# First-phase rebalancing of the hybrid attention/conv/PEER block: a deeper weight prefetch, on-chip broadcast of c, adaLN columns moved to GpSimd and ScalarE, and conv work ahead of V

A Trainium2 kernel in Tile, reviewed for correctness before it was run.

## The reference

~~~python
import jax, jax.numpy as jnp
from jax import lax
import numpy as np
D_MODEL = 1024
BATCH = 1
SEQ = 256
DEPTH = 1
D_MIX = D_MODEL
ATTN_HEADS = 8
HEAD_DIM = 64
D_ATTN = ATTN_HEADS * HEAD_DIM
CONV_GROUPS = 8
D_CONV = D_MIX - D_ATTN
CONV_WIDTH = 3
IDX_HEADS = 8
IDX_DIM = 64
MAX_TOPK = 256
Q_BLOCK = 128
PEER_HEADS = 8
PEER_KEYS = 128
PEER_EXPERTS = PEER_KEYS * PEER_KEYS
PEER_HALF = 128
PEER_QDIM = 2 * PEER_HALF
PEER_TOPK = 16
EPS = 1e-6
SPLITS = [D_ATTN, D_ATTN, D_ATTN, D_CONV, D_CONV, D_CONV, IDX_HEADS * IDX_DIM, IDX_DIM, IDX_HEADS]
D_IN = sum(SPLITS)
kernel_name = "hybrid_dsa_shortconv_peer_block"
def rms_norm(x, w):
    xf = x.astype(jnp.float32)
    y = xf * lax.rsqrt(jnp.mean(xf * xf, axis=-1, keepdims=True) + EPS)
    return (y * w.astype(jnp.float32)).astype(x.dtype)
def _gather_rows(t, idx):
    return jax.vmap(lambda tb, ib: tb[ib])(t, idx)
def dsa_attention(q, k, v, iq, ik, iw):
    B, L = q.shape[0], q.shape[1]
    topk = min(MAX_TOPK, L // 4)
    n_blocks = L // Q_BLOCK
    s_pos = jnp.arange(L)
    att_scale = HEAD_DIM ** -0.5
    idx_scale = (IDX_DIM ** -0.5) * (IDX_HEADS ** -0.5)
    def block_fn(blk):
        start = blk * Q_BLOCK
        qb = lax.dynamic_slice_in_dim(q, start, Q_BLOCK, axis=1)
        iqb = lax.dynamic_slice_in_dim(iq, start, Q_BLOCK, axis=1)
        iwb = lax.dynamic_slice_in_dim(iw, start, Q_BLOCK, axis=1)
        t_pos = start + jnp.arange(Q_BLOCK)
        rel = jax.nn.relu(jnp.einsum('bqhd,bsd->bqhs', iqb, ik).astype(jnp.float32))
        score = jnp.einsum('bqhs,bqh->bqs', rel, iwb.astype(jnp.float32)) * idx_scale
        causal = s_pos[None, None, :] <= t_pos[None, :, None]
        score = jnp.where(causal, score, -jnp.inf)
        _, sel = lax.top_k(score, topk)
        k_sel = _gather_rows(k, sel)
        v_sel = _gather_rows(v, sel)
        logits = jnp.einsum('bqhd,bqkhd->bhqk', qb, k_sel).astype(jnp.float32) * att_scale
        valid = (sel <= t_pos[None, :, None])[:, None, :, :]
        logits = jnp.where(valid, logits, -jnp.inf)
        p = jax.nn.softmax(logits, axis=-1).astype(v.dtype)
        o = jnp.einsum('bhqk,bqkhd->bqhd', p, v_sel)
        return o.reshape(B, Q_BLOCK, ATTN_HEADS * HEAD_DIM)
    out = lax.map(block_fn, jnp.arange(n_blocks))
    return out.transpose(1, 0, 2, 3).reshape(B, L, ATTN_HEADS * HEAD_DIM)
def short_conv(b_gate, c_gate, xc, conv_w, conv_b):
    L = xc.shape[1]
    u = c_gate * xc
    up = jnp.pad(u, ((0, 0), (CONV_WIDTH - 1, 0), (0, 0)))
    y = conv_b
    for j in range(CONV_WIDTH):
        y = y + conv_w[j] * up[:, j:j + L]
    return b_gate * y
def peer_ffn(h, peer_wq, peer_subkeys, peer_u, peer_v):
    B, L, D = h.shape
    n_blocks = L // Q_BLOCK
    hb_all = h.reshape(B, n_blocks, Q_BLOCK, D).transpose(1, 0, 2, 3)
    def block_fn(hb):
        q = (hb @ peer_wq).reshape(B, Q_BLOCK, PEER_HEADS, 2, PEER_HALF)
        s = jnp.einsum('bqhpd,hpnd->bqhpn', q, peer_subkeys).astype(jnp.float32)
        vals, idx = lax.top_k(s, PEER_TOPK)
        combo = vals[..., 0, :, None] + vals[..., 1, None, :]
        ids = idx[..., 0, :, None] * PEER_KEYS + idx[..., 1, None, :]
        combo = combo.reshape(B, Q_BLOCK, PEER_HEADS, PEER_TOPK * PEER_TOPK)
        ids = ids.reshape(B, Q_BLOCK, PEER_HEADS, PEER_TOPK * PEER_TOPK)
        top_s, pos = lax.top_k(combo, PEER_TOPK)
        expert = jnp.take_along_axis(ids, pos, axis=-1)
        g = jax.nn.softmax(top_s, axis=-1).astype(hb.dtype)
        u_sel = peer_u[expert]
        a = jax.nn.gelu(jnp.einsum('bqhkd,bqd->bqhk', u_sel, hb))
        v_sel = peer_v[expert]
        return jnp.einsum('bqhk,bqhkd->bqd', g * a, v_sel)
    out = lax.map(block_fn, hb_all)
    return out.transpose(1, 0, 2, 3).reshape(B, L, D)
def setup_inputs(seed: int = 0) -> dict:
    key = jax.random.key(seed)
    ks = jax.random.split(key, 20)
    f32 = jnp.float32
    nrm = lambda k, shape, s: jax.random.normal(k, shape, f32) * s
    return {
        "x": nrm(ks[0], (BATCH, SEQ, D_MODEL), 1.0),
        "c": nrm(ks[1], (BATCH, D_MODEL), 1.0),
        "norm1_w": 1.0 + nrm(ks[2], (D_MODEL,), 0.02),
        "norm2_w": 1.0 + nrm(ks[3], (D_MODEL,), 0.02),
        "w_ada": nrm(ks[4], (D_MODEL, 6 * D_MODEL), D_MODEL ** -0.5),
        "b_ada": nrm(ks[5], (6 * D_MODEL,), 0.02),
        "w_in": nrm(ks[6], (D_MODEL, D_IN), D_MODEL ** -0.5),
        "q_norm_w": 1.0 + nrm(ks[7], (HEAD_DIM,), 0.02),
        "k_norm_w": 1.0 + nrm(ks[8], (HEAD_DIM,), 0.02),
        "conv_w": nrm(ks[9], (CONV_WIDTH, D_CONV), CONV_WIDTH ** -0.5),
        "conv_b": nrm(ks[10], (D_CONV,), 0.01),
        "attn_out_norm_w": 1.0 + nrm(ks[11], (D_ATTN,), 0.02),
        "conv_out_norm_w": 1.0 + nrm(ks[12], (D_CONV,), 0.02),
        "w_out": nrm(ks[13], (D_MIX, D_MODEL), D_MIX ** -0.5),
        "peer_wq": nrm(ks[14], (D_MODEL, PEER_HEADS * PEER_QDIM), D_MODEL ** -0.5),
        "peer_subkeys": nrm(ks[15], (PEER_HEADS, 2, PEER_KEYS, PEER_HALF), PEER_HALF ** -0.5),
        "peer_u": nrm(ks[16], (PEER_EXPERTS, D_MODEL), D_MODEL ** -0.5),
        "peer_v": nrm(ks[17], (PEER_EXPERTS, D_MODEL), PEER_HEADS ** -0.5),
    }
def reference(x, c, norm1_w, norm2_w, w_ada, b_ada, w_in, q_norm_w, k_norm_w,
              conv_w, conv_b, attn_out_norm_w, conv_out_norm_w, w_out,
              peer_wq, peer_subkeys, peer_u, peer_v):
    B, L, _ = x.shape
    mod = jax.nn.silu(c) @ w_ada + b_ada
    shift1, scale1, gate1, shift2, scale2, gate2 = [m[:, None, :] for m in jnp.split(mod, 6, axis=-1)]
    for _ in range(DEPTH):
        h = rms_norm(x, norm1_w) * (1.0 + scale1) + shift1
        proj = h @ w_in
        offs = np.cumsum(SPLITS)[:-1].tolist()
        q, k, v, cb, cc, cx, iq, ik, iw = jnp.split(proj, offs, axis=-1)
        q = rms_norm(q.reshape(B, L, ATTN_HEADS, HEAD_DIM), q_norm_w)
        k = rms_norm(k.reshape(B, L, ATTN_HEADS, HEAD_DIM), k_norm_w)
        v = v.reshape(B, L, ATTN_HEADS, HEAD_DIM)
        iq = iq.reshape(B, L, IDX_HEADS, IDX_DIM)
        y_attn = dsa_attention(q, k, v, iq, ik, iw)
        y_conv = short_conv(cb, cc, cx, conv_w, conv_b)
        y_mix = jnp.concatenate([rms_norm(y_attn, attn_out_norm_w),
                                 rms_norm(y_conv, conv_out_norm_w)], axis=-1)
        x = x + gate1 * (y_mix @ w_out)
        h2 = rms_norm(x, norm2_w) * (1.0 + scale2) + shift2
        x = x + gate2 * peer_ffn(h2, peer_wq, peer_subkeys, peer_u, peer_v)
    return x
_drawn_inputs = setup_inputs
def setup_inputs(seed=0):
    import zlib
    import numpy as np
    out = dict(_drawn_inputs(seed))
    spreads = {}
    factors = {'norm2_w': 10.736,
     'q_norm_w': 8.0,
     'k_norm_w': 8.0,
     'conv_b': 8.0,
     'attn_out_norm_w': 12.183,
     'conv_out_norm_w': 13.36}
    for name, (base, spread) in spreads.items():
        noise = np.random.default_rng([zlib.crc32(name.encode()), seed]).standard_normal(out[name].shape)
        drawn = base * np.exp(spread * noise) if base else spread * noise
        out[name] = __import__('jax').numpy.asarray(drawn.astype(out[name].dtype))
    for name, factor in factors.items():
        out[name] = (out[name] * factor).astype(out[name].dtype)
    return out
~~~

## The kernel before

This version passed the check below.

~~~python
from contextlib import ExitStack
import numpy as np
import concourse.bass as bass
import concourse.tile as tile
from concourse import mybir
F32 = mybir.dt.float32
F32R = mybir.dt.float32r
I32 = mybir.dt.int32
U32 = mybir.dt.uint32
AF = mybir.ActivationFunctionType
OP = mybir.AluOpType
AX = mybir.AxisListType
PSUM = bass.MemoryType.PSUM
D = 1024
L = 256
KD = D // 128
NT = L // 128
H = 8
HD = 64
EPS = 1e-6
NEG = -3.4028234663852886e38
HID = -1.0e30
IDX_TOPK = 64
IDX_SCALE = (64 ** -0.5) * (8 ** -0.5)
ATT_SCALE = HD ** -0.5
NJ = 128
PAIRS = [16 // (a + 1) for a in range(16)]
NC2 = sum(PAIRS)
GT = 4
AHEAD = 2
NF = 8
FULL = (6, 9, 12, 15, 20)
ADA_AFTER = {4: 2, **{n: 1 for n in range(23) if n != 4}}
MIX = [("c", 0), ("c", 1), ("c", 2), ("v", 0), ("v", 1), ("c", 3)]
STARTS = (0, 6, 7)
LATE = 6
PACE = {}
WARM = (20, 18)
BUDGET1 = 1.4
BUDGET = 1.38
J0 = 64
def layout(a):
    o = {}
    o["x"] = a["x"][0]
    o["ct"] = a["c"][0].reshape(KD, 128).T
    o["c_row"] = a["c"].reshape(1, D)
    w_ada = a["w_ada"].reshape(KD, 128, 6, D)
    o["w_gate"] = w_ada.transpose(2, 0, 1, 3)[[2, 5]]
    w_mod = a["w_ada"].reshape(D, 6, KD, 128).transpose(1, 2, 3, 0)
    o["w_mod"] = w_mod[[1, 0, 4, 3]]
    b_ada = a["b_ada"].reshape(6, D)
    o["b_gate"] = b_ada[[2, 5]]
    cols = [b_ada[1], b_ada[0], b_ada[4], b_ada[3], a["norm1_w"], a["norm2_w"]]
    o["cols"] = np.stack(cols).reshape(6, KD, 128).transpose(2, 0, 1)
    w = a["w_in"].reshape(KD, 128, -1)
    q, k, v, cb, cc, cx, iq = (w[:, :, i * 512:(i + 1) * 512] for i in range(7))
    ik = w[:, :, 3584:3648]
    iw = w[:, :, 3648:3656]
    def stat(z):
        n = z.shape[2] // 128
        return z.reshape(KD, 128, n, 128).transpose(2, 1, 0, 3)
    first = np.concatenate([stat(np.concatenate([ik] + [iw] * 8, axis=2)), stat(iq), stat(q)])
    o["w_first"] = first[:NF].transpose(2, 1, 0, 3)
    o["w_q3"] = first[NF:]
    o["w_c"] = np.stack([stat(cc), stat(cx), stat(cb)], axis=1)
    kv = np.stack([k, v])
    o["w_kv"] = kv.reshape(2, 2, 4, 128, 2, 256).transpose(0, 4, 1, 3, 2, 5)
    o["aow"] = a["attn_out_norm_w"].reshape(1, 512)
    o["qk_w"] = np.stack([np.tile(a["q_norm_w"], 2), np.tile(a["k_norm_w"], 2)], axis=1)
    o["conv"] = np.stack([a["conv_w"][0], a["conv_w"][1], a["conv_w"][2], a["conv_b"],
                          a["conv_out_norm_w"]]).reshape(5, 4, 128).transpose(2, 1, 0)
    o["w_out"] = a["w_out"].reshape(KD, 128, D)
    o["wq"] = stat(a["peer_wq"].reshape(KD, 128, 2048))
    o["sk"] = a["peer_subkeys"].reshape(16, 128, 128).transpose(2, 0, 1)
    o["pu"] = a["peer_u"].reshape(128, 128, KD, 128).transpose(1, 3, 2, 0)
    o["pv"] = a["peer_v"].reshape(128, 128, D).transpose(1, 0, 2)
    return {n: np.ascontiguousarray(z) for n, z in o.items()}
def flat(ap):
    return ap.rearrange("p a b -> p (a b)")
def body(tc, i, out):
    nc = tc.nc
    ctx = ExitStack()
    def pool(name, bufs=1, **kw):
        return ctx.enter_context(tc.tile_pool(name=name, bufs=bufs, **kw))
    keep = pool("keep")
    raws = pool("raws", 3)
    his = pool("his", 3)
    los = pool("los", 3)
    p_acc = pool("p_acc", 4, space=PSUM)
    p_mm = pool("p_mm", 2, space=PSUM)
    p_g = pool("p_g", 2, space=PSUM)
    raw_pools = [raws]
    turn = [0]
    count = [-1]
    def load(src):
        turn[0] += 1
        raw = raw_pools[turn[0] % len(raw_pools)].tile([128, D], F32, name="raw")
        nc.sync.dma_start(out=raw, in_=src)
        return raw
    def split(hi, lo, src):
        nc.scalar.copy(hi, src)
        nc.vector.tensor_tensor(lo, src, hi.bitcast(F32), op=OP.subtract)
    def mm3(ps, a, b, first, last):
        nc.tensor.matmul(ps, a[0], b[0], start=first, stop=False)
        nc.tensor.matmul(ps, a[0], b[1], start=False, stop=False)
        nc.tensor.matmul(ps, a[1], b[0], start=False, stop=last)
    def warm(n):
        ps = p_g.tile([128, 128], F32, name="pg")
        for _ in range(n):
            nc.tensor.matmul(ps, ones, ones, start=True, stop=True)
    queue = []
    loaded = []
    ahead = []
    def pump(depth):
        while queue and len(loaded) < depth:
            src, use = queue.pop(0)
            loaded.append((load(src), use))
    def advance():
        pump(1)
        raw, use = loaded.pop(0)
        if use is not None:
            use(raw)
            return
        count[0] += 1
        if count[0] in FULL:
            ahead.append((raw,))
            return
        hi = his.tile([128, D], F32R, name="hi")
        lo = los.tile([128, D], F32R, name="lo")
        split(hi, lo, raw)
        ahead.append((hi, lo))
    def fill(n=AHEAD, depth=1):
        while (queue or loaded) and len(ahead) < n:
            pump(depth)
            advance()
        pump(depth)
    def take():
        fill(1)
        return ahead.pop(0)
    ct = keep.tile([128, KD], F32, name="ct")
    nc.sync.dma_start(out=ct, in_=i["ct"])
    ones = keep.tile([128, 128], F32, name="ones")
    nc.vector.memset(ones, 1.0)
    iota = keep.tile([128, 128], F32, name="iota")
    nc.gpsimd.iota(iota, pattern=[[1, 128]], base=0, channel_multiplier=0,
                   allow_small_or_imprecise_dtypes=True)
    ident = keep.tile([128, 128], F32, name="ident")
    nc.gpsimd.affine_select(out=ident, in_=ones, pattern=[[-1, 128]], compare_op=OP.is_equal,
                            fill=0.0, base=0, channel_multiplier=1)
    eps = keep.tile([128, 1], F32, name="eps")
    nc.vector.memset(eps, EPS)
    sc = keep.tile([128, KD], F32, name="sc")
    xs = keep.tile([128, NT, D], F32, name="xs")
    gate2 = keep.tile([128, D], F32, name="gate2")
    h2h = keep.tile([128, KD, L], F32R, name="h2h")
    h2l = keep.tile([128, KD, L], F32R, name="h2l")
    p1 = ExitStack()
    p1.enter_context(tc.manual_schedule())
    def pool1(name, bufs=1, **kw):
        return p1.enter_context(tc.tile_pool(name=name, bufs=bufs, **kw))
    raws1 = pool1("raws1", 3)
    a1 = pool1("a1")
    wk = pool1("wk", 2)
    w1 = pool1("w1")
    raw_pools.append(raws1)
    def rstd(dst, ssq, n):
        nc.scalar.activation(out=dst, in_=ssq, func=AF.Sqrt, scale=1.0 / n, bias=eps)
        nc.vector.reciprocal(dst, dst)
    cr = a1.tile([128, D], F32, name="cr")
    nc.sync.dma_start(out=cr, in_=i["c_row"].broadcast_to([128, D]))
    nc.scalar.activation(out=cr, in_=cr, func=AF.Silu)
    nc.scalar.activation(out=sc, in_=ct, func=AF.Silu)
    for tb in range(NT):
        nc.sync.dma_start(out=xs[:, tb], in_=i["x"][tb * 128:(tb + 1) * 128])
    cols = a1.tile([128, 6, KD], F32, name="cols")
    nc.gpsimd.dma_start(out=cols, in_=i["cols"])
    gate1 = a1.tile([128, D], F32, name="gate1")
    nc.gpsimd.memset(gate1, 0.0)
    nc.gpsimd.dma_start(out=gate1[0:1], in_=i["b_gate"][0:1])
    qkw2 = a1.tile([128, 2], F32, name="qkw2")
    nc.gpsimd.dma_start(out=qkw2, in_=i["qk_w"])
    cw = a1.tile([128, 4, 5], F32, name="cw")
    nc.gpsimd.dma_start(out=cw, in_=i["conv"])
    aow = a1.tile([128, 512], F32, name="aow")
    nc.gpsimd.dma_start(out=aow, in_=i["aow"].broadcast_to([128, 512]))
    mc = a1.tile([128, 4, KD], F32, name="mc")
    def mod_col(m, k):
        def use(raw):
            nc.vector.tensor_tensor_reduce(out=raw, in0=raw, in1=cr, scale=1.0, scalar=0.0,
                                           op0=OP.mult, op1=OP.add, accum_out=mc[:, m, k:k + 1])
        return use
    def add_row(acc, k):
        def use(raw):
            nc.vector.scalar_tensor_tensor(acc, raw, sc[:, k:k + 1], acc, op0=OP.mult, op1=OP.add)
        return use
    def ready_cols(m, s):
        nc.vector.scalar_tensor_tensor(mc[:, m, s], mc[:, m, s], 1.0, cols[:, m, s], op0=OP.add, op1=OP.add)
        nc.vector.tensor_tensor(mc[:, m, s], mc[:, m, s], cols[:, 4 + m // 2, s], op=OP.mult)
        nc.vector.tensor_tensor(mc[:, m + 1, s], mc[:, m + 1, s], cols[:, m + 1, s], op=OP.add)
    side = []
    xr = a1.tile([128, NT], F32, name="xr")
    ss2 = a1.tile([128, NT, 2], F32, name="ss2")
    h1 = [a1.tile([128, KD, L], F32R, name=n) for n in ("h1h", "h1l")]
    hT = a1.tile([128, KD, L], F32, name="hT")
    def normed(tb):
        nc.vector.tensor_tensor(xr[:, tb:tb + 1], ss2[:, tb, 0:1], ss2[:, tb, 1:2], op=OP.add)
        rstd(xr[:, tb:tb + 1], xr[:, tb:tb + 1], D)
        dg = wk.tile([128, 128], F32, name="dg")
        nc.vector.tensor_scalar(dg, ident, xr[:, tb:tb + 1], None, op0=OP.mult)
        return dg
    def sumsq(tb, g):
        s = slice(g * 512, (g + 1) * 512)
        jk = wk.tile([128, 512], F32, name="jk")
        nc.scalar.activation(out=jk, in_=xs[:, tb, s], func=AF.Square, accum_out=ss2[:, tb, g:g + 1])
    def transposed(pt, tb, g, dg):
        for k in range(4):
            c = (g * 4 + k) * 128
            nc.tensor.matmul(pt[:, k], xs[:, tb, c:c + 128], dg, start=True, stop=True)
    pf = [p_acc.tile([128, 2, L], F32, name="acc") for _ in range(NF // 2)]
    def low(k):
        nc.vector.tensor_tensor(h1[1][:, k], hT[:, k], h1[0][:, k].bitcast(F32), op=OP.subtract)
    def chunk(k):
        def use(raw):
            ready_cols(0, slice(k, k + 1))
            v = hT[:, k]
            nc.scalar.activation(out=v, in_=v, func=AF.Identity, scale=mc[:, 0, k:k + 1], bias=mc[:, 1, k:k + 1])
            nc.scalar.copy(h1[0][:, k], v)
            for n in range(NF):
                nc.tensor.matmul(pf[n // 2][:, n % 2], raw[:, n * 128:n * 128 + 128], v,
                                 start=k == 0 and n % 2 == 0, stop=k == KD - 1 and n % 2 == 1)
            if k:
                low(k - 1)
        return use
    W = [(i["w_kv"][0, u, kh].rearrange("p k c -> p (k c)"), None) for u in range(2) for kh in range(2)]
    W += [(i["w_q3"][0].rearrange("p k c -> p (k c)"), None)]
    for z, n in MIX:
        if z == "c":
            W += [(i["w_c"][n, z].rearrange("p k c -> p (k c)"), None) for z in range(3)]
        else:
            W += [(i["w_kv"][1, n, kh].rearrange("p k c -> p (k c)"), None) for kh in range(2)]
    W += [(i["w_out"][n], None) for n in range(KD)]
    W += [(i["wq"][hp].rearrange("p k c -> p (k c)"), None) for hp in range(16)]
    W += [(i["pu"][j].rearrange("p k c -> p (k c)"), None) for j in range(NJ)]
    ada = [(i["w_gate"][0, k], add_row(gate1, k)) for k in range(KD)]
    ada += [(i["w_mod"][m, k], mod_col(m, k)) for m in (2, 3) for k in range(KD)]
    for k in range(KD):
        queue.append((i["w_mod"][0, k], mod_col(0, k)))
        queue.append((i["w_mod"][1, k], mod_col(1, k)))
        queue.append((i["w_first"][k].rearrange("p n c -> p (n c)"), chunk(k)))
    for n, w in enumerate(W):
        queue.append(w)
        for _ in range(ADA_AFTER.get(n, 0)):
            queue.append(ada.pop(0))
    assert not ada
    for j in range(NJ):
        if j >= 16 and j % 8 == 0 and j < 80:
            k = (j - 16) // 8
            queue.append((i["w_gate"][1, k], add_row(gate2, k)))
        queue.append((i["pv"][j], None))
    pump(6)
    for tb in range(NT):
        for g in range(2):
            sumsq(tb, g)
    advance()
    dgs = [normed(tb) for tb in range(NT)]
    for tb in range(NT):
        for g in range(2):
            pt = p_mm.tile([128, 4, 128], F32, name="mm")
            transposed(pt, tb, g, dgs[tb])
            nc.scalar.copy(hT[:, g * 4:g * 4 + 4, tb * 128:tb * 128 + 128], pt)
    for n in range(1, 3 * KD):
        pump(6)
        advance()
    low(KD - 1)
    fill(AHEAD, 6)
    wa = pool1("wa", 2)
    a2 = pool1("a2")
    iqT = a1.tile([128, 4, L], F32, name="iqT")
    ikT = a1.tile([128, L], F32, name="ikT")
    iwT = a1.tile([128, L], F32, name="iwT")
    iwt = a1.tile([128, NT, 8], F32, name="iwt")
    kn = a1.tile([128, NT, 512], F32, name="kn")
    vt = a1.tile([128, NT, 512], F32, name="vt")
    kT = a1.tile([128, 4, L], F32, name="kT")
    qT = a1.tile([128, 4, L], F32, name="qT")
    ssk = a1.tile([128, NT, H], F32, name="ssk")
    rk = a1.tile([128, NT, H], F32, name="rk")
    rq = a1.tile([128, NT, H], F32, name="rq")
    qkw = a1.tile([128, 1], F32, name="qkw")
    nc.vector.tensor_scalar(qkw, qkw2[:, 0:1], qkw2[:, 1:2], ATT_SCALE, op0=OP.mult, op1=OP.mult)
    blk = a1.tile([128, 2], F32, name="blk")
    nc.vector.memset(blk, 0.0)
    nc.vector.memset(blk[0:64, 0:1], 1.0)
    nc.vector.memset(blk[64:128, 1:2], 1.0)
    ymh = a1.tile([128, KD, L], F32R, name="ymh")
    yml = a1.tile([128, KD, L], F32R, name="yml")
    yc = a1.tile([128, 4, L], F32, name="yc")
    rc = a1.tile([128, L], F32, name="rc")
    ysq = kn.rearrange("p t (n c) -> p (t n) c", c=L)
    SS = [128 * (tb + 1) for tb in range(NT)]
    TS = [slice(tb * 128, tb * 128 + 128) for tb in range(NT)]
    isc = [a1.tile([128, SS[tb]], F32, name=f"isc{tb}") for tb in range(NT)]
    mb = [a1.tile([128, SS[tb]], F32, name=f"mb{tb}") for tb in range(NT)]
    state = {}
    done = set()
    def four(k):
        pp = (p_g, p_mm)[(k // 2) % 2]
        return pp, ("pg", "mm")[(k // 2) % 2]
    def indexer():
        ps = p_mm.tile([128, NT, 8], F32, name="mm")
        for tb in range(NT):
            nc.tensor.matmul(ps[:, tb], iwT[64:72, TS[tb]], ident[64:72, 64:72], start=True, stop=True)
        nc.vector.tensor_scalar(iwt, ps, IDX_SCALE, None, op0=OP.mult)
        yield 1
        prev = []
        for hp in range(5):
            cur = []
            if hp < 4:
                n = 0
                for h in (2 * hp, 2 * hp + 1):
                    for tb in range(NT):
                        p = slice((h % 2) * 64, (h % 2) * 64 + 64)
                        pp, tag = four(n)
                        n += 1
                        sp = pp.tile([128, SS[tb]], F32, name=tag)
                        nc.tensor.matmul(sp, iqT[p, hp, TS[tb]], ikT[p, :SS[tb]], start=True, stop=True)
                        cur.append((h, tb, sp))
            nxt = []
            for h, tb, sp in cur:
                rl = wk.tile([128, SS[tb]], F32, name=f"rl{tb}")
                nc.scalar.activation(out=rl, in_=sp, func=AF.Relu)
                nxt.append((h, tb, rl))
            for h, tb, rl in prev:
                if h == 0:
                    nc.vector.tensor_scalar(isc[tb], rl, iwt[:, tb, h:h + 1], None, op0=OP.mult)
                else:
                    nc.vector.scalar_tensor_tensor(isc[tb], rl, iwt[:, tb, h:h + 1], isc[tb],
                                                   op0=OP.mult, op1=OP.add)
            prev = nxt
            yield 1
        for tb in range(NT):
            nc.gpsimd.affine_select(out=isc[tb], in_=isc[tb], pattern=[[-1, SS[tb]]], compare_op=OP.is_ge,
                                    fill=NEG, base=tb * 128, channel_multiplier=1)
        yield 1
        mx = [a1.tile([128, 8], F32, name=f"mx{tb}") for tb in range(NT)]
        work = [a1.tile([128, SS[tb]], F32, name=f"work{tb}") for tb in range(NT)]
        cur = isc
        for r in range(IDX_TOPK // 8):
            for tb in range(NT):
                nc.vector.max(out=mx[tb], in_=cur[tb])
            for tb in range(NT):
                nc.vector.match_replace(out=work[tb], in_to_replace=mx[tb], in_values=cur[tb], imm_value=NEG)
            cur = work
            if r % 3:
                yield 1
        for tb in range(NT):
            nc.vector.tensor_tensor(mb[tb], work[tb], isc[tb], op=OP.is_equal)
        for tb in range(NT):
            nc.vector.tensor_scalar(mb[tb], mb[tb], HID, None, op0=OP.mult)
        state["mask"] = True
        yield 1
    def knorm():
        rstd(rk, ssk, HD)
        for tb in range(NT):
            kv = kn[:, tb].rearrange("p (h d) -> p h d", d=64)
            nc.vector.tensor_tensor(kv, kv, rk[:, tb, :, None].to_broadcast([128, H, HD]), op=OP.mult)
        yield 1
        for tb in range(NT):
            pt = p_mm.tile([128, 4, 128], F32, name="mm")
            for n in range(4):
                nc.tensor.transpose(pt[:, n], kn[:, tb, n * 128:n * 128 + 128], ident)
            nc.scalar.activation(out=kT[:, :, TS[tb]], in_=pt, func=AF.Copy, scale=qkw)
        state["k"] = True
        yield 1
    sq4 = vt.rearrange("p t (n c) -> p (t n) c", c=L)
    def qnorm():
        pq = p_mm.tile([128, NT, H], F32, name="mm")
        for n in range(4):
            for tb in range(NT):
                nc.tensor.matmul(pq[:, tb, 2 * n:2 * n + 2], sq4[:, n, TS[tb]], blk, start=True, stop=True)
        rstd(rq, pq, HD)
        yield 1
    mxs = a1.tile([128, NT, H], F32, name="mxs")
    rs = a1.tile([128, NT, H], F32, name="rs")
    ssa = a1.tile([128, NT], F32, name="ssa")
    ra = a1.tile([128, NT], F32, name="ra")
    nm = a1.tile([128, NT, H], F32, name="nm")
    yas = {}
    def attend(tb):
        S, t = SS[tb], TS[tb]
        ml = a2.tile([128, H, S], F32, name=f"ml{tb}")
        for g in range(2):
            for n in range(4):
                h = g * 4 + n
                p = slice((h % 2) * 64, (h % 2) * 64 + 64)
                pp, tag = four(n)
                sp = pp.tile([128, S], F32, name=tag)
                nc.tensor.matmul(sp, qT[p, h // 2, t], kT[p, h // 2, :S], start=True, stop=True)
                nc.vector.tensor_tensor_reduce(out=ml[:, h], in0=sp, in1=mb[tb], scale=1.0, scalar=NEG,
                                               op0=OP.add, op1=OP.max, accum_out=mxs[:, tb, h:h + 1])
            yield 1
        nc.vector.scalar_tensor_tensor(nm[:, tb], mxs[:, tb], -1.0, rq[:, tb], op0=OP.mult, op1=OP.mult)
        for h in range(H):
            nc.scalar.activation(out=ml[:, h], in_=ml[:, h], func=AF.Exp, scale=rq[:, tb, h:h + 1],
                                 bias=nm[:, tb, h:h + 1], accum_out=rs[:, tb, h:h + 1])
            if h % 2:
                yield 1
        nc.vector.reciprocal(rs[:, tb], rs[:, tb])
        pts = []
        for g in range(2):
            for sb in range(tb + 1):
                pt = p_mm.tile([128, 4, 128], F32, name="mm")
                for n in range(4):
                    nc.tensor.transpose(pt[:, n], ml[:, g * 4 + n, sb * 128:sb * 128 + 128], ident)
                sT = wa.tile([128, 4, 128], F32, name=f"sT{tb}{sb}")
                nc.scalar.copy(sT, pt)
                pts.append(sT)
            yield 1
        while not state.get("v"):
            yield 1
        po = p_g.tile([128, H, HD], F32, name="pg")
        for h in range(H):
            for sb in range(tb + 1):
                nc.tensor.matmul(po[:, h], pts[(h // 4) * (tb + 1) + sb][:, h % 4],
                                 vt[:, sb, h * 64:h * 64 + 64], start=sb == 0, stop=sb == tb)
        ya = wa.tile([128, H, HD], F32, name="ya")
        nc.vector.tensor_tensor(ya, po, rs[:, tb, :, None].to_broadcast([128, H, HD]), op=OP.mult)
        yield 1
        sq = wk.tile([128, 512], F32, name="sq")
        nc.scalar.activation(out=sq, in_=flat(ya), func=AF.Square, accum_out=ssa[:, tb:tb + 1])
        yas[tb] = ya
        yield 1
    def attend_out():
        rstd(ra, ssa, 512)
        for tb in range(NT):
            nc.vector.scalar_tensor_tensor(flat(yas[tb]), flat(yas[tb]), ra[:, tb:tb + 1], aow,
                                           op0=OP.mult, op1=OP.mult)
        yield 1
        for tb in range(NT):
            pt = p_mm.tile([128, 4, 128], F32, name="mm")
            for n in range(4):
                nc.tensor.transpose(pt[:, n], flat(yas[tb])[:, n * 128:n * 128 + 128], ident)
            split(ymh[:, 0:4, TS[tb]], yml[:, 0:4, TS[tb]], pt)
        done.add(0)
        yield 1
    def conv_out():
        pss = p_mm.tile([128, L], F32, name="mm")
        for n in range(4):
            nc.tensor.matmul(pss, ones, ysq[:, n], start=n == 0, stop=n == 3)
        yield 1
        nc.scalar.activation(out=rc, in_=pss, func=AF.Sqrt, scale=1.0 / 512, bias=eps)
        nc.vector.reciprocal(rc, rc)
        yield 1
        for n in range(4):
            y = yc[:, n]
            nc.vector.tensor_tensor(y, y, rc, op=OP.mult)
            nc.scalar.activation(out=ymh[:, 4 + n], in_=y, func=AF.Copy, scale=cw[:, n, 4:5])
            if n % 2:
                yield 1
        for n in range(4):
            nc.vector.scalar_tensor_tensor(yml[:, 4 + n], yc[:, n], cw[:, n, 4:5], ymh[:, 4 + n].bitcast(F32),
                                           op0=OP.mult, op1=OP.subtract)
        done.add(1)
        yield 1
    def ev_copy(dst):
        def f(ps):
            nc.scalar.copy(dst, ps[0])
        return f
    def ev_ik(ps):
        nc.scalar.copy(ikT[0:64], ps[0][0:64])
        nc.scalar.copy(ikT[64:128], ps[0][0:64])
        nc.scalar.copy(iwT[64:72], ps[0][64:72])
    def ev_k(u):
        def f(ps):
            for tb in range(NT):
                dst = kn[:, tb, u * 256:u * 256 + 256]
                nc.scalar.copy(dst, ps[tb])
                sq = wk.tile([128, 4, 64], F32, name="sq")
                nc.scalar.activation(out=flat(sq), in_=dst, func=AF.Square)
                nc.vector.tensor_reduce(out=ssk[:, tb, u * 4:u * 4 + 4], in_=sq, axis=AX.X, op=OP.add)
        return f
    def ev_v(u):
        def f(ps):
            for tb in range(NT):
                nc.scalar.copy(vt[:, tb, u * 256:u * 256 + 256], ps[tb])
            state["v"] = u == 1
        return f
    def ev_q(n):
        def f(ps):
            nc.scalar.copy(qT[:, n], ps[0])
            nc.scalar.activation(out=sq4[:, n], in_=ps[0], func=AF.Square)
        return f
    def ev_cc(n):
        def f(ps):
            state["cc"] = wk.tile([128, L], F32, name="cc")
            nc.scalar.copy(state["cc"], ps[0])
            state["up"] = wk.tile([128, L + 2], F32, name="up")
            nc.gpsimd.memset(state["up"][:, 0:2], 0.0)
        return f
    def ev_cx(n):
        def f(ps):
            up = state["up"]
            nc.vector.tensor_tensor(up[:, 2:], ps[0], state["cc"], op=OP.mult)
            y = yc[:, n]
            nc.vector.tensor_scalar(y, up[:, 0:L], cw[:, n, 0:1], cw[:, n, 3:4], op0=OP.mult, op1=OP.add)
            for j in range(1, 3):
                nc.vector.scalar_tensor_tensor(y, up[:, j:j + L], cw[:, n, j:j + 1], y, op0=OP.mult, op1=OP.add)
        return f
    def ev_cb(n):
        def f(ps):
            y = yc[:, n]
            nc.vector.tensor_tensor(y, ps[0], y, op=OP.mult)
            nc.scalar.activation(out=ysq[:, n], in_=y, func=AF.Square)
        return f
    def mm_T(ps, w, half):
        for k in range(half * 4, half * 4 + 4):
            s = slice(k * 128, k * 128 + 128)
            if len(w) == 1:
                nc.tensor.matmul(ps[0], w[0][:, s], hT[:, k], start=k == 0, stop=k == KD - 1)
                continue
            mm3(ps[0], (w[0][:, s], w[1][:, s]), (h1[0][:, k], h1[1][:, k]), k == 0, k == KD - 1)
    def mm_kv(kh):
        def f(ps, w, half):
            for k4 in range(half * 2, half * 2 + 2):
                k = kh * 4 + k4
                s = slice(k4 * 256, k4 * 256 + 256)
                for tb in range(NT):
                    if len(w) == 1:
                        nc.tensor.matmul(ps[tb], hT[:, k, TS[tb]], w[0][:, s], start=k == 0, stop=k == KD - 1)
                        continue
                    mm3(ps[tb], (h1[0][:, k, TS[tb]], h1[1][:, k, TS[tb]]), (w[0][:, s], w[1][:, s]),
                        k == 0, k == KD - 1)
        return f
    evs = [ev_ik] + [ev_copy(iqT[:, n]) for n in range(4)] + [ev_q(n) for n in range(NF - 5)]
    for n in range(NF):
        evs[n]([pf[n // 2][:, n % 2]])
    jobs = []
    for u in range(2):
        jobs += [(mm_kv(0), 2, None), (mm_kv(1), 0, ev_k(u))]
    jobs += [(mm_T, 1, ev_q(n)) for n in range(NF - 5, 4)]
    for z, n in MIX:
        if z == "c":
            jobs += [(mm_T, 1, ev_cc(n)), (mm_T, 1, ev_cx(n)), (mm_T, 1, ev_cb(n))]
        else:
            jobs += [(mm_kv(0), 2, None), (mm_kv(1), 0, ev_v(n))]
    starts = dict(zip(STARTS, (indexer(), knorm(), qnorm())))
    pend = None
    ps = None
    mid = None
    late = {}
    def step(tb):
        if tb in late and next(late[tb], 0) == 0:
            late.pop(tb)
    def work(times=1):
        if len(yas) == NT and not late:
            side.append(attend_out())
            yas[NT] = None
        for z in list(side):
            for _ in range(times):
                if next(z, 0) == 0:
                    side.remove(z)
                    break
    for n, (mm, banks, ev) in enumerate(jobs):
        if n in starts:
            side.append(starts[n])
        if n >= LATE and state.get("k") and state.pop("mask", False):
            late[0], late[1] = attend(0), attend(1)
        w = take()
        fill(AHEAD, 6)
        if banks:
            ps = [p_acc.tile([128, 256], F32, name="acc") for _ in range(banks)]
        mm(ps, w, 0)
        step(0)
        mm(ps, w, 1)
        if pend is not None:
            pend()
        pend = (lambda ev=ev, ps=ps: ev(ps)) if ev is not None else None
        step(1)
        work(PACE.get(n, 1))
    pend()
    side.append(conv_out())
    def row_done(acc):
        for n in range(2):
            s = slice(n * 512, (n + 1) * 512)
            ps = p_mm.tile([128, 512], F32, name="mm")
            nc.tensor.matmul(ps, ones, acc[:, s], start=True, stop=True)
            nc.scalar.copy(acc[:, s], ps)
    po = [[p_acc.tile([128, 512], F32, name="acc") for _ in range(2)] for _ in range(NT)]
    def out_proj(n, tb, w, ds=(0, 1)):
        k = n
        t = TS[tb]
        for d in ds:
            s = slice(d * 512, d * 512 + 512)
            mm3(po[tb][d], (ymh[:, k, t], yml[:, k, t]), (w[0][:, s], w[1][:, s]), n == 0, n == KD - 1)
    ws = {}
    for n in range(KD):
        ws[n] = take()
        fill(min(AHEAD, KD - 1 - n), 6)
        while n // 4 not in done:
            for tb in range(NT):
                step(tb)
            work()
        if n < KD - 2:
            for tb in range(NT):
                out_proj(n, tb, ws[n])
                step(tb)
        if n == 0:
            row_done(gate1)
        work()
    def after(tb):
        for d in range(2):
            s = slice(d * 512, d * 512 + 512)
            tmp = wa.tile([128, 512], F32, name="tmp", tag="ya")
            nc.vector.tensor_tensor(tmp, po[tb][d], gate1[:, s], op=OP.mult)
            nc.vector.tensor_tensor(xs[:, tb, s], xs[:, tb, s], tmp, op=OP.add)
            sumsq(tb, d)
    while side:
        work()
    ready_cols(2, slice(0, KD))
    nc.gpsimd.memset(gate2, 0.0)
    nc.gpsimd.dma_start(out=gate2[0:1], in_=i["b_gate"][1:2])
    def second(tb, dg):
        vs = []
        pts = []
        for g in range(2):
            pt = (p_mm, p_g)[g].tile([128, 4, 128], F32, name=("mm", "pg")[g])
            transposed(pt, tb, g, dg)
            pts.append(pt)
        for g in (1, 0):
            v = wa.tile([128, 4, 128], F32, name="v", tag="sT00")
            for z in range(4):
                k = g * 4 + z
                if g:
                    nc.scalar.activation(out=v[:, z], in_=pts[g][:, z], func=AF.Identity,
                                         scale=mc[:, 2, k:k + 1], bias=mc[:, 3, k:k + 1])
                else:
                    nc.vector.tensor_scalar(v[:, z], pts[g][:, z], mc[:, 2, k:k + 1], mc[:, 3, k:k + 1],
                                            op0=OP.mult, op1=OP.add)
            vs.append((g, v))
        yield 1
        for g, v in reversed(vs):
            s = (slice(None), slice(g * 4, g * 4 + 4), TS[tb])
            split(h2h[s], h2l[s], v)
        yield 1
    for tb in range(NT):
        for d in range(2):
            for n in range(KD - 2, KD):
                out_proj(n, tb, ws[n], (d,))
        after(tb)
        if tb == 0:
            gens = [second(0, normed(0))]
    next(gens[0])
    warm(WARM[0])
    gens.append(second(1, normed(1)))
    next(gens[0])
    next(gens[1])
    warm(WARM[1])
    next(gens[1])
    raw_pools.pop()
    fill(AHEAD)
    p1.close()
    B0 = pool("B0").tile([128, NJ // 2, L], F32, name="B0")
    tr = pool("tr")
    gw = pool("gw", 2)
    Ti = tr.tile([128, L], F32, name="Ti")
    Tj = tr.tile([128, L], F32, name="Tj")
    Tg = tr.tile([128, L], F32, name="Tg")
    p2 = ExitStack()
    r1 = p2.enter_context(tc.tile_pool(name="r1", bufs=1))
    r2 = p2.enter_context(tc.tile_pool(name="r2", bufs=2))
    def retrieve():
        skT = r1.tile([128, 16, 128], F32, name="skT")
        nc.scalar.dma_start(out=skT, in_=i["sk"])
        v16 = [r1.tile([128, 16, 16], F32, name=f"v16{tb}") for tb in range(NT)]
        x16 = [r1.tile([128, 16, 16], U32, name=f"x16{tb}") for tb in range(NT)]
        def top16(items, tag):
            ws = []
            for c, v, x in items:
                nc.vector.max(out=v[:, 0:8], in_=c)
            yield 0.4
            for c, v, x in items:
                nc.vector.max_index(out=x[:, 0:8], in_max=v[:, 0:8], in_values=c)
            yield 0.4
            for n, (c, v, x) in enumerate(items):
                w = r2.tile([128, c.shape[-1]], F32, name=f"{tag}{n}")
                nc.vector.match_replace(out=w, in_to_replace=v[:, 0:8], in_values=c, imm_value=NEG)
                ws.append(w)
            yield 0.4
            for w, (c, v, x) in zip(ws, items):
                nc.vector.max(out=v[:, 8:16], in_=w)
            yield 0.4
            for w, (c, v, x) in zip(ws, items):
                nc.vector.max_index(out=x[:, 8:16], in_max=v[:, 8:16], in_values=w)
            yield 0.4
        def stage1(hp, sg):
            return top16([(sg[:, tb], v16[tb][:, hp], x16[tb][:, hp]) for tb in range(NT)], "wv")
        def ready():
            while todo:
                yield from stage1(*todo.pop(0))
        def scores(hp, pqT):
            ps = p_acc.tile([128, NT, 128], F32, name="acc")
            for tb in range(NT):
                nc.tensor.matmul(ps[:, tb], pqT[:, tb * 128:tb * 128 + 128], skT[:, hp], start=True, stop=True)
            sg = r2.tile([128, NT, 128], F32, name="sg", bufs=10)
            nc.scalar.copy(sg, ps)
            todo.append((hp, sg))
        todo = []
        prev = None
        cur = iter(())
        left = 0.0
        for hp in range(16):
            w = take()
            fill()
            ps = p_mm.tile([128, L], F32, name="mm")
            for k in range(KD):
                s = slice(k * 128, k * 128 + 128)
                mm3(ps, (w[0][:, s], w[1][:, s]), (h2h[:, k], h2l[:, k]), k == 0, k == KD - 1)
                if k == 6 and prev is not None:
                    scores(hp - 1, prev)
            prev = r2.tile([128, L], F32, name="pqT")
            nc.scalar.copy(prev, ps)
            if hp > 2:
                left += BUDGET1
            while left > 0:
                z = next(cur, None)
                if z is None:
                    if not todo:
                        break
                    cur = stage1(*todo.pop(0))
                else:
                    left -= z
        scores(15, prev)
        yield 0
        yield from cur
        yield from ready()
        TB = range(NT)
        vv = [v16[tb].rearrange("p (h z) k -> p h z k", z=2) for tb in TB]
        xf = [r1.tile([128, 16, 16], F32, name=f"xf{tb}") for tb in TB]
        xv = [z.rearrange("p (h z) k -> p h z k", z=2) for z in xf]
        for tb in TB:
            nc.vector.tensor_copy(xf[tb], x16[tb])
        for tb in TB:
            nc.vector.tensor_scalar(xv[tb][:, :, 0], xv[tb][:, :, 0], 128.0, None, op0=OP.mult)
        yield 1.2
        cv = [r1.tile([128, H, NC2], F32, name=f"cv{tb}") for tb in TB]
        ce = [r1.tile([128, H, NC2], F32, name=f"ce{tb}") for tb in TB]
        o = 0
        a = 0
        while a < 16:
            nb = PAIRS[a]
            na = 1
            while a + na < 16 and PAIRS[a + na] == nb:
                na += 1
            for tb in TB:
                for c, s in ((cv[tb], vv[tb]), (ce[tb], xv[tb])):
                    dst = c[:, :, o:o + na * nb]
                    if nb == 1:
                        in0 = s[:, :, 0, a:a + na]
                        in1 = s[:, :, 1, 0:1].to_broadcast([128, H, na])
                    elif na == 1:
                        in0 = s[:, :, 0, a:a + 1].to_broadcast([128, H, nb])
                        in1 = s[:, :, 1, 0:nb]
                    else:
                        dst = dst.rearrange("p h (a b) -> p h a b", b=nb)
                        in0 = s[:, :, 0, a:a + na, None].to_broadcast([128, H, na, nb])
                        in1 = s[:, :, 1, None, 0:nb].to_broadcast([128, H, na, nb])
                    nc.vector.tensor_tensor(dst, in0, in1, op=OP.add)
            o += na * nb
            a += na
            yield 0.5
        tv = [r1.tile([128, H, 16], F32, name=f"tv{tb}") for tb in TB]
        tx = [r1.tile([128, H, 16], U32, name=f"tx{tb}") for tb in TB]
        for h in range(H):
            yield from top16([(cv[tb][:, h], tv[tb][:, h], tx[tb][:, h]) for tb in TB], "wc")
        tf = [r1.tile([128, H, 16], F32, name=f"tf{tb}") for tb in TB]
        gg = [r1.tile([128, H, 16], F32, name=f"gg{tb}") for tb in TB]
        gs = [r1.tile([128, H], F32, name=f"gs{tb}") for tb in TB]
        ef = [r1.tile([128, H, 16], F32, name=f"ef{tb}") for tb in TB]
        for tb in TB:
            nc.vector.tensor_copy(tf[tb], tx[tb])
            nc.vector.tensor_tensor(gg[tb], tv[tb], tv[tb][:, :, 0:1].to_broadcast([128, H, 16]), op=OP.subtract)
            nc.scalar.activation(out=flat(gg[tb]), in_=flat(gg[tb]), func=AF.Exp)
        yield 0.6
        for tb in TB:
            for h in range(H):
                for k in range(16):
                    ju = r2.tile([128, NC2], F32, name="ju")
                    nc.vector.scalar_tensor_tensor(ju, iota[:, :NC2], tf[tb][:, h, k:k + 1], ce[tb][:, h],
                                                   op0=OP.is_equal, op1=OP.mult,
                                                   accum_out=ef[tb][:, h, k:k + 1])
                    if k % 2:
                        yield 0.37
            nc.vector.tensor_reduce(out=gs[tb], in_=gg[tb], axis=AX.X, op=OP.add)
            nc.vector.reciprocal(gs[tb], gs[tb])
            nc.vector.tensor_tensor(gg[tb], gg[tb], gs[tb][:, :, None].to_broadcast([128, H, 16]), op=OP.mult)
            ei = r1.tile([128, 128], I32, name="ei")
            nc.vector.tensor_copy(ei, flat(ef[tb]))
            yield 0.8
            ih = r1.tile([128, 128], I32, name="ih")
            nc.vector.tensor_scalar(ih, ei, 7, None, op0=OP.arith_shift_right)
            nc.vector.tensor_scalar(ei, ei, 127, None, op0=OP.bitwise_and)
            fi = r1.tile([128, 2, 128], F32, name="fi")
            nc.vector.tensor_copy(fi[:, 0], ih)
            nc.vector.tensor_copy(fi[:, 1], ei)
            pt = p_acc.tile([128, 3, 128], F32, name="acc")
            nc.tensor.transpose(pt[:, 0], fi[:, 0], ident)
            nc.tensor.transpose(pt[:, 1], fi[:, 1], ident)
            nc.tensor.transpose(pt[:, 2], flat(gg[tb]), ident)
            t = slice(tb * 128, tb * 128 + 128)
            nc.scalar.mul(Ti[:, t], pt[:, 0], -1.0)
            nc.scalar.copy(Tj[:, t], pt[:, 1])
            nc.scalar.copy(Tg[:, t], pt[:, 2])
            yield 0.6
    B1 = None
    def Bj(j):
        return B0[:, j] if j < NJ // 2 else B1[:, j - NJ // 2]
    def u_tile(j, done):
        w = take()
        fill()
        ps = p_mm.tile([128, L], F32, name="mm")
        for k in range(KD):
            s = slice(k * 128, k * 128 + 128)
            mm3(ps, (w[0][:, s], w[1][:, s]), (h2h[:, k], h2l[:, k]), k == 0, k == KD - 1)
        b = Bj(j)
        if done < L:
            nc.scalar.activation(out=b[:, done:], in_=ps[:, done:], func=AF.Gelu_apprx_tanh)
        if done > 0:
            ge = gw.tile([128, L], F32, name="ge")
            nc.scalar.activation(out=ge[:, :done], in_=ps[:, :done], func=AF.Gelu_apprx_tanh)
            nc.vector.tensor_tensor(b[:, :done], b[:, :done], ge[:, :done], op=OP.mult)
    def g_tile(g, j):
        ps = p_g.tile([128, GT, 128], F32, name="pg")
        oi = gw.tile([128, GT, 128], F32, name="oi")
        oj = gw.tile([128, GT, 128], F32, name="oj")
        for n in range(GT):
            t = g * GT + n
            nc.scalar.activation(out=oi[:, n], in_=iota, func=AF.Square, bias=Ti[:, t:t + 1])
            nc.vector.tensor_scalar(oj[:, n], iota, Tj[:, t:t + 1], Tg[:, t:t + 1],
                                    op0=OP.is_equal, op1=OP.mult)
        nc.scalar.activation(out=oi, in_=oi, func=AF.Relu, scale=-4.0, bias=1.0)
        for n in range(GT):
            nc.tensor.matmul(ps[:, n], oi[:, n], oj[:, n], start=True, stop=True)
        t = slice(g * GT, g * GT + GT)
        hb = NJ // 2
        pv = ps.rearrange("p t j -> p j t")
        for B, j0 in ((B0, 0), (B1, hb)):
            m = min(max(j - j0, 0), hb)
            if m:
                nc.vector.tensor_tensor(B[:, :m, t], pv[:, j0:j0 + m], B[:, :m, t], op=OP.mult)
            if m < hb:
                nc.scalar.copy(B[:, m:, t], pv[:, j0 + m:j0 + hb])
    order = ExitStack()
    order.enter_context(tc.manual_schedule(engines={mybir.EngineType.DVE}))
    gen = retrieve()
    next(gen)
    left = 0.0
    for j in range(J0):
        u_tile(j, 0)
        left += BUDGET
        while left > 0:
            left -= next(gen, 99.0)
    for _ in gen:
        pass
    p2.close()
    order.close()
    B1 = pool("B1").tile([128, NJ // 2, L], F32, name="B1")
    for s in range(NJ - J0):
        g = s
        if g < L // GT:
            g_tile(g, J0 + s)
        u_tile(J0 + s, min(GT * (g + 1), L))
    po = [[p_acc.tile([128, 512], F32, name="acc") for _ in range(2)] for _ in range(NT)]
    def v_tile(j, tb, d, wh, wl, v, c=slice(0, 512)):
        t = slice(tb * 128, tb * 128 + 128)
        s = slice(d * 512 + c.start, d * 512 + c.stop)
        mm3(po[tb][d][:, c], (wh[:, t], wl[:, t]), (v[0][:, s], v[1][:, s]), j == 0, j == NJ - 1)
    def finish(tb, d, c):
        s = slice(d * 512 + c.start, d * 512 + c.stop)
        tmp = raws.tile([128, D], F32, name="raw")[:, c]
        nc.vector.tensor_tensor(tmp, po[tb][d][:, c], gate2[:, s], op=OP.mult)
        nc.vector.tensor_tensor(tmp, xs[:, tb, s], tmp, op=OP.add)
        nc.sync.dma_start(out=out[tb * 128:tb * 128 + 128, s], in_=tmp)
    last = []
    for j in range(NJ):
        v = take()
        fill(min(AHEAD, NJ - 1 - j))
        wh = gw.tile([128, L], F32R, name="wh", tag="oi")
        wl = gw.tile([128, L], F32R, name="wl", tag="oj")
        split(wh, wl, Bj(j))
        if j >= NJ - 2:
            last.append((j, wh, wl, v))
            continue
        for tb in range(NT):
            for d in range(2):
                v_tile(j, tb, d, wh, wl, v)
        if j == 96:
            row_done(gate2)
    for tb in range(NT):
        for d in range(2):
            parts = 1
            for n in range(parts):
                c = slice(n * 512 // parts, (n + 1) * 512 // parts)
                for j, wh, wl, v in last:
                    v_tile(j, tb, d, wh, wl, v, c)
                finish(tb, d, c)
    ctx.close()
def kernel(**inputs):
    import concourse.bacc as bacc
    from concourse.bass_utils import run_bass_kernel_spmd
    nc = bacc.Bacc("TRN2", target_bir_lowering=False, num_devices=1)
    arrays, ins = {}, {}
    for name, a in layout({n: np.asarray(z) for n, z in inputs.items()}).items():
        arrays[f"in_{name}_dram"] = a
        ins[name] = nc.dram_tensor(f"in_{name}_dram", a.shape, mybir.dt.from_np(a.dtype),
                                   kind="ExternalInput").ap()
    out = nc.dram_tensor("out_0_dram", (L, D), F32, kind="ExternalOutput").ap()
    with tile.TileContext(nc) as tc:
        body(tc, ins, out)
    r = run_bass_kernel_spmd(nc, [arrays], core_ids=[0])
    return r.results[0]["out_0_dram"].reshape(1, L, D)
~~~

## The change

The change shortens the first phase. A third raw-weight pool allows nine loads in flight during the first 24 tiles, `c` is broadcast by a one-row matmul instead of a 128-row DMA, and the first sum of squares moves to VectorE. The later modulation rows and columns go to GpSimd and ScalarE to unload VectorE. All four conv groups now precede V, so `conv_out` overlaps the V projections and the output projection can start on the conv rows through `KO`.

~~~diff
--- before.py
+++ after.py
@@ -28,11 +28,12 @@
 NC2 = sum(PAIRS)
 GT = 4
 AHEAD = 2
 NF = 8
-FULL = (6, 9, 12, 15, 20)
+FULL = (6, 9, 12, 15)
+KO = (4, 5, 6, 7, 0, 1, 2, 3)
 ADA_AFTER = {4: 2, **{n: 1 for n in range(23) if n != 4}}
-MIX = [("c", 0), ("c", 1), ("c", 2), ("v", 0), ("v", 1), ("c", 3)]
+MIX = [("c", 0), ("c", 1), ("c", 2), ("c", 3), ("v", 0), ("v", 1)]
 STARTS = (0, 6, 7)
 LATE = 6
 PACE = {}
 WARM = (20, 18)
@@ -160,19 +161,24 @@
         return p1.enter_context(tc.tile_pool(name=name, bufs=bufs, **kw))
     raws1 = pool1("raws1", 3)
     a1 = pool1("a1")
     wk = pool1("wk", 2)
-    w1 = pool1("w1")
-    raw_pools.append(raws1)
+    p0 = ExitStack()
+    raws0 = p0.enter_context(tc.tile_pool(name="raws0", bufs=3))
+    raw_pools += [raws1, raws0]
     def rstd(dst, ssq, n):
         nc.scalar.activation(out=dst, in_=ssq, func=AF.Sqrt, scale=1.0 / n, bias=eps)
         nc.vector.reciprocal(dst, dst)
     cr = a1.tile([128, D], F32, name="cr")
-    nc.sync.dma_start(out=cr, in_=i["c_row"].broadcast_to([128, D]))
-    nc.scalar.activation(out=cr, in_=cr, func=AF.Silu)
-    nc.scalar.activation(out=sc, in_=ct, func=AF.Silu)
+    nc.scalar.dma_start(out=cr[0:1], in_=i["c_row"])
     for tb in range(NT):
         nc.sync.dma_start(out=xs[:, tb], in_=i["x"][tb * 128:(tb + 1) * 128])
+    nc.scalar.activation(out=sc, in_=ct, func=AF.Silu)
+    crs = [p_g.tile([128, 512], F32, name="pg") for _ in range(2)]
+    for g in range(2):
+        nc.tensor.matmul(crs[g], ones[0:1], cr[0:1, g * 512:g * 512 + 512], start=True, stop=True)
+    for g in range(2):
+        nc.scalar.activation(out=cr[:, g * 512:g * 512 + 512], in_=crs[g], func=AF.Silu)
     cols = a1.tile([128, 6, KD], F32, name="cols")
     nc.gpsimd.dma_start(out=cols, in_=i["cols"])
     gate1 = a1.tile([128, D], F32, name="gate1")
     nc.gpsimd.memset(gate1, 0.0)
@@ -188,8 +194,18 @@
         def use(raw):
             nc.vector.tensor_tensor_reduce(out=raw, in0=raw, in1=cr, scale=1.0, scalar=0.0,
                                            op0=OP.mult, op1=OP.add, accum_out=mc[:, m, k:k + 1])
         return use
+    def mod_col_late(m, k):
+        def use(raw):
+            nc.gpsimd.tensor_tensor(raw, raw, cr, op=OP.mult)
+            nc.scalar.activation(out=raw, in_=raw, func=AF.Copy, accum_out=mc[:, m, k:k + 1])
+        return use
+    def add_row_late(acc, k):
+        def use(raw):
+            nc.gpsimd.tensor_scalar(raw, raw, sc[:, k:k + 1], None, op0=OP.mult)
+            nc.gpsimd.tensor_tensor(acc, acc, raw, op=OP.add)
+        return use
     def add_row(acc, k):
         def use(raw):
             nc.vector.scalar_tensor_tensor(acc, raw, sc[:, k:k + 1], acc, op0=OP.mult, op1=OP.add)
         return use
@@ -203,8 +219,10 @@
     h1 = [a1.tile([128, KD, L], F32R, name=n) for n in ("h1h", "h1l")]
     hT = a1.tile([128, KD, L], F32, name="hT")
     def normed(tb):
         nc.vector.tensor_tensor(xr[:, tb:tb + 1], ss2[:, tb, 0:1], ss2[:, tb, 1:2], op=OP.add)
+        return diagonal(tb)
+    def diagonal(tb):
         rstd(xr[:, tb:tb + 1], xr[:, tb:tb + 1], D)
         dg = wk.tile([128, 128], F32, name="dg")
         nc.vector.tensor_scalar(dg, ident, xr[:, tb:tb + 1], None, op0=OP.mult)
         return dg
@@ -237,13 +255,13 @@
         if z == "c":
             W += [(i["w_c"][n, z].rearrange("p k c -> p (k c)"), None) for z in range(3)]
         else:
             W += [(i["w_kv"][1, n, kh].rearrange("p k c -> p (k c)"), None) for kh in range(2)]
-    W += [(i["w_out"][n], None) for n in range(KD)]
+    W += [(i["w_out"][k], None) for k in KO]
     W += [(i["wq"][hp].rearrange("p k c -> p (k c)"), None) for hp in range(16)]
     W += [(i["pu"][j].rearrange("p k c -> p (k c)"), None) for j in range(NJ)]
-    ada = [(i["w_gate"][0, k], add_row(gate1, k)) for k in range(KD)]
-    ada += [(i["w_mod"][m, k], mod_col(m, k)) for m in (2, 3) for k in range(KD)]
+    ada = [(i["w_gate"][0, k], add_row_late(gate1, k)) for k in range(KD)]
+    ada += [(i["w_mod"][m, k], mod_col_late(m, k)) for m in (2, 3) for k in range(KD)]
     for k in range(KD):
         queue.append((i["w_mod"][0, k], mod_col(0, k)))
         queue.append((i["w_mod"][1, k], mod_col(1, k)))
         queue.append((i["w_first"][k].rearrange("p n c -> p (n c)"), chunk(k)))
@@ -256,22 +274,27 @@
         if j >= 16 and j % 8 == 0 and j < 80:
             k = (j - 16) // 8
             queue.append((i["w_gate"][1, k], add_row(gate2, k)))
         queue.append((i["pv"][j], None))
-    pump(6)
+    pump(9)
+    dgs = []
+    for tb in range(NT):
+        jk = flat(hT[:, 4 * tb:4 * tb + 4])
+        nc.vector.tensor_tensor_reduce(out=jk, in0=xs[:, tb], in1=xs[:, tb], scale=1.0, scalar=0.0,
+                                       op0=OP.mult, op1=OP.add, accum_out=xr[:, tb:tb + 1])
+        dgs.append(diagonal(tb))
     for tb in range(NT):
         for g in range(2):
-            sumsq(tb, g)
-    advance()
-    dgs = [normed(tb) for tb in range(NT)]
-    for tb in range(NT):
-        for g in range(2):
-            pt = p_mm.tile([128, 4, 128], F32, name="mm")
+            pp, tag = ((p_mm, "mm"), (p_g, "pg"))[tb]
+            pt = pp.tile([128, 4, 128], F32, name=tag)
             transposed(pt, tb, g, dgs[tb])
             nc.scalar.copy(hT[:, g * 4:g * 4 + 4, tb * 128:tb * 128 + 128], pt)
-    for n in range(1, 3 * KD):
-        pump(6)
+    for n in range(3 * KD):
+        pump(9 if n < 2 * KD else 6)
         advance()
+        if n == 2 * KD:
+            raw_pools.pop()
+    p0.close()
     low(KD - 1)
     fill(AHEAD, 6)
     wa = pool1("wa", 2)
     a2 = pool1("a2")
@@ -574,30 +597,31 @@
         mm(ps, w, 1)
         if pend is not None:
             pend()
         pend = (lambda ev=ev, ps=ps: ev(ps)) if ev is not None else None
+        if n == 4 + 3 * 4 + 2:
+            side.append(conv_out())
         step(1)
         work(PACE.get(n, 1))
     pend()
-    side.append(conv_out())
     def row_done(acc):
         for n in range(2):
             s = slice(n * 512, (n + 1) * 512)
             ps = p_mm.tile([128, 512], F32, name="mm")
             nc.tensor.matmul(ps, ones, acc[:, s], start=True, stop=True)
             nc.scalar.copy(acc[:, s], ps)
     po = [[p_acc.tile([128, 512], F32, name="acc") for _ in range(2)] for _ in range(NT)]
     def out_proj(n, tb, w, ds=(0, 1)):
-        k = n
+        k = KO[n]
         t = TS[tb]
         for d in ds:
             s = slice(d * 512, d * 512 + 512)
             mm3(po[tb][d], (ymh[:, k, t], yml[:, k, t]), (w[0][:, s], w[1][:, s]), n == 0, n == KD - 1)
     ws = {}
     for n in range(KD):
         ws[n] = take()
         fill(min(AHEAD, KD - 1 - n), 6)
-        while n // 4 not in done:
+        while KO[n] // 4 not in done:
             for tb in range(NT):
                 step(tb)
             work()
         if n < KD - 2:
~~~

## The check

The check is the build for the chip, then a run in the instruction-level simulator with its race detector on. The run must end, and the outputs must be finite and agree with the reference within bounds. The ways it can end:

A. it passes
B. a data race: two accesses to the same memory (SBUF, PSUM or DRAM) that nothing orders, a PSUM bank conflict among them
C. a semaphore race: a wait that different increments can meet, or an increment or clear that is not ordered with a wait and can change what the wait sees
D. deadlock or hang: instructions wait on each other for ever, whether the build finds the cycle, the simulator stops, or the run times out
E. NaN or inf turns up in an output or on the way
F. wrong values: finite, but they differ from the reference by more than the check allows
G. a read of memory that was never written or still holds another tile's data, or an access out of bounds
H. the build refuses the kernel: no space, an operand or instruction that the hardware rules do not allow, or a check of the builder such as low-precision accumulation
I. the chip stops the program with an error

## The review, before the run

**Raw-tile rotation.** `raw_pools` holds three pools of three slots.
- `pump(9)` takes turns 1–9, three per pool. Trips n=1..15 add one load each, which ends at turn 24, exactly the 3·KD items of the first phase.
- Trips 16–18 load nothing, because 8, 7 and 6 tiles are still loaded. `raw_pools.pop()` at n=16 therefore precedes turn 25.
- `raws0` gets turns 2, 5, …, 23. The last is item 22, consumed at n=22, before `p0.close()`.
- Turns 25–30 alternate `raws1`/`raws`. Each finds a slot whose item was already consumed (for turn 25, turns 16 and 19).
- `raws0` is the newest open pool when closed, and `wa` and `a2` open afterwards. Its 12 KiB sits below the roughly 28 KiB those two need, so the peak does not rise. The dropped `w1` had no tiles.
- The later `raw_pools.pop()` still removes `raws1`.

**FULL tiles.** Indices 6, 9, 12, 15 are now the four `cx` tiles. `mm_T` handles `len(w) == 1`. Before the matmul of a FULL tile at load t, the code consumes only up to t+4, and those loads precede t+6 on the SP queue. A load that must wait for a slot cannot block its own release.

**c broadcast.** Only `cr[0:1]` is loaded and only that row feeds the K=1 matmul. The Silu writes cover all 128 rows before any reader. Each `crs` tile is 512 fp32, one bank. `p_g` has two slots, and they are free again before the tb=1 transposes need them, since the Silu reads come earlier in ScalarE order.

**First norm.** The junk output covers `hT[:, 4*tb:4*tb+4]`, 1024 elements. Copies over both g and tb then overwrite all of `hT`. `xr` holds the complete sum, so `diagonal` correctly skips the `ss2` addition. The second norm still uses `normed`.

**Late ada work.** `gpsimd.tensor_tensor` followed by Copy with `accum_out` computes the same dot product. `add_row_late` computes `acc + raw*sc`. Every operand is in SBUF. Gate1's eight rows end after W[6], before `row_done(gate1)`. The last `mc` item follows W[22] and is consumed on the way to W[23], before `ready_cols(2, …)`.

**Aliases.** `ysq` lives in `kn`, whose transposes are traced at n=7, before the first `ev_cb` at n=8. `sq4` lives in `vt`; `qnorm` reads it at n=7 and V now lands at n=19 or later. `conv_out` starts at n=18, and `ev_cb(3)` ran at n=17.

**Output order.** W uses `KO`, `out_proj` uses `k = KO[n]`, and the wait tests `KO[n] // 4`. Start and stop flags follow n. `state["v"]` becomes true in the final `pend()`, so both `attend` generators resume inside the n=0 wait loop. They are exhausted by the `step(tb)` calls after `out_proj` at n=0, and the next `work()` queues `attend_out`. `done` gets 0 long before n=4.

**Accumulator banks.** At n=19, `p_acc` holds two V0 and two V1 banks, exactly four. `po` follows once `ev_v(1)` has drained the last two.

**Least trusted place.** `conv_out` writes `pss` in `p_mm` at n=18 and reads it at the end of n=19. In between, `attend` requests three more `p_mm` tiles (one for tb=0, two for tb=1). A fixed rotation over two slots would make the second of them wait for the `rc` activation, which ScalarE reaches only after that tile's copy: a cycle. Slots come from a free pool at first write, however. The other bank is released by `nc.scalar.copy(sT, pt)` and is reused for all three, so PE advances.

**Numerics.** Sums are reordered in fp32, so differences are near 1e-7. A top-k flip is possible but unlikely.

Chances: A 0.86, B 0.01, C 0.01, D 0.04, E 0.01, F 0.03, G 0.01, H 0.03, I 0.00.

Forecast: A

## The result

The version passed the check. It also gave the right result on a Trainium2 chip.

## An earlier try

An earlier version of this change was refused by the build:

~~~text
ValueError: Not enough space for pool "a2" with 12 kb per partition, max_allocated=0 in MemoryType.SB. There was 11.5625 kb per partition left
  Pool allocated at kernel.py:161
  line 942, in kernel: body(tc, ins, out)
  line 930, in body: ctx.close()
~~~

From that version to this one:

~~~diff
--- before.py
+++ after.py
@@ -228,7 +228,7 @@
         return dg
     def sumsq(tb, g):
         s = slice(g * 512, (g + 1) * 512)
-        jk = wk.tile([128, D], F32, name="jk")[:, s]
+        jk = wk.tile([128, 512], F32, name="jk")
         nc.scalar.activation(out=jk, in_=xs[:, tb, s], func=AF.Square, accum_out=ss2[:, tb, g:g + 1])
     def transposed(pt, tb, g, dg):
         for k in range(4):
@@ -278,7 +278,7 @@
     pump(9)
     dgs = []
     for tb in range(NT):
-        jk = wk.tile([128, D], F32, name="jk")
+        jk = flat(hT[:, 4 * tb:4 * tb + 4])
         nc.vector.tensor_tensor_reduce(out=jk, in0=xs[:, tb], in1=xs[:, tb], scale=1.0, scalar=0.0,
                                        op0=OP.mult, op1=OP.add, accum_out=xr[:, tb:tb + 1])
         dgs.append(diagonal(tb))
~~~

## Which parts matter

Each of these was run through the same check:

- the change without its part at lines 241 to 274 (from `W += [(i["w_out"][n], None) for n in range(KD)]`) of the kernel before: was refused by the build ("AssertionError: assertion failed: !self.released /   line 732, in retrieve: fill() /   line 137, in fill: pump(depth)")

## Why

The pass, the refused earlier try and the run with a part left out settle two places directly. The others rest on reading the code.

**SBUF space.** The earlier try put the first norm's junk output in `wk.tile([128, D], F32, name="jk")`. With two buffers that tag costs 8 KiB per partition. The build refused pool `a2`, which needs 12 kb for `ml0` (4) and `ml1` (8), because 11.5625 kb was left.

The passing version writes the junk into `flat(hT[:, 4 * tb:4 * tb + 4])` and returns `sumsq` to `[128, 512]`. That frees 4 KiB, so by this count about 3.56 KiB remains after `a2`. The junk does no harm, because the copies out of `pt` over all `g` and `tb` overwrite the whole of `hT` before it is used.

`raws0` takes 12 KiB, but `p0.close()` comes before `wa` (16 KiB) and `a2` open, so it does not add to their peak.

**Pool list.** `raw_pools += [raws1, raws0]` needs two pops. The run without the part at lines 241 to 274 kept the append but lost the pop at `n == 2 * KD` and `p0.close()`.

The later `raw_pools.pop()` then removed `raws0` instead of `raws1`, and `p1.close()` released `raws1` while it was still listed. A load in `retrieve` met `!self.released`. By elimination that pool is `raws1`, since `raws` stays open until the end.

In the passing version the turn counts agree. `pump(9)` gives turns 1 to 9, trips 1 to 15 give turns 10 to 24, and trips 16 to 18 load nothing. Turn 25 is issued on trip 19, after the pop on trip 16. The last `raws0` tile, turn 23, is consumed on trip 22, before `p0.close()`.

**`pss` in `p_mm`.** `conv_out` writes it in `work` on job 18 and reads it into `rc` in `work` on job 19. Between the two, in code order, `attend(0)` asks for one `p_mm` tile and `attend(1)` for two.

With strict rotation over two slots, the second of these would wait for the `rc` read, which stands later in ScalarE order than that tile's own `nc.scalar.copy(sT, pt)`. Slots come from a free pool, so the bank that each copy frees serves the next tile. The pass agrees with this. A second long-lived `p_mm` tile open at that point would leave no slot (not run).

**Output order.** `KO` appears in `W`, in `k = KO[n]` and in `while KO[n] // 4 not in done`. Dropping it from `W` alone would pair mixed rows with the wrong `w_out` block and give wrong values. The run without the part did drop it there, but the build stopped first, so that effect was not run.

**Reused views.** `ysq` lies in `kn`. The last reads of `kn` are on job 7, and the first `ev_cb` runs on job 8. `sq4` lies in `vt`. `qnorm` reads it on job 7, and the first `ev_v` now runs on job 19.

**Late modulation.** Gate1's eight rows are queued by `W[6]` and the last `mc` column after `W[22]`. Both are consumed before `row_done(gate1)` and `ready_cols(2, ...)`.

**Not settled.** The one part left out bundles the pool handling, `KO`, the late modulation and the first norm, and it failed on the pool list. No run isolates the other three. The margin by which the outputs agree is not shown, nor is any timing.

## On a chip

The version gave the right result on a Trainium2 chip, so correctness there rests on that run. Nothing shown says whether the phase became faster. The Trainium skill's page "VectorE: DVE Perf Modes" measures stale reads of a `[P,1]` value between two VectorE instructions with no semaphore, so the `xr` chain in `diagonal` relies on the generated waits.

## The review in hindsight

The forecast of A was right. Two steps decided it. The first was the turn count, which put `raw_pools.pop()` on trip 16 before turn 25, the last `raws0` tile on trip 22 before `p0.close()`, and left the later pop to remove `raws1`. The run without the part at lines 241 to 274 shows how much hung on this, since there the build stopped at a released pool.

The second was the `p_mm` argument. The review counted three requests between the write and the read of `pss`, showed that strict rotation would close a cycle, and closed the doubt with slots taken from a free pool at first write.

One real gap concerns space. The review argued that "the peak does not rise" from `raws0` against `wa` and `a2`. It checked the junk view in `hT` only for being overwritten. It did not say that the view also keeps `wk` at its old size, and the earlier try shows that this was needed: with `jk` at `[128, D]` the build was short by 0.4375 kb. The conclusion still held, because the printed code has `jk` at 512 columns in `sumsq` and takes no `wk` tile for the first norm's junk output.

## What to carry to other kernels

When a change adds a pool to a list of live pools, count every append against every pop and check which pool each pop removes before the matching close. Here the build refused the kernel when a load next reached a pool that was released but still listed. Count scratch outputs too: widening one junk tag costs its extra size times `bufs`, and here 4 KiB decided whether a pool opened later fitted. Where a view of another buffer is to take the junk output instead, check that the buffer holds nothing still needed, that the junk write is ordered before the overwrite, and that the overwrite covers the whole view before any read.
